# A change to a kernel

A Trainium2 kernel in Tile. Each change is traced through the code before it is run; then its result is given, and at the end why.

## The inputs

From the reference program:

~~~python
D_MODEL = 1024
BATCH = 1
SEQ = 512
DEPTH = 1
CHUNK = 64
Q_BLOCK = 128
D_A = D_MODEL // 2
N_A = 64
H_A = D_A // N_A
LORA_W = max(32, int(round(1.8 * D_A ** 0.5 / 32)) * 32)
LORA_A = max(32, int(round(1.8 * D_A ** 0.5 / 32)) * 32)
LORA_G = max(32, int(round(0.6 * D_A ** 0.8 / 32)) * 32)
LNX_EPS = 64e-5
D_B = D_MODEL // 2
HD_B = 64
H_B = D_B // HD_B
D_FF = ((8 * D_MODEL // 3 + 255) // 256) * 256
RMS_EPS = 1e-6
SHIFT_COLS = 3 * D_A + LORA_W + LORA_A + LORA_G
FOX_COLS = 3 * D_B + H_B
IN_COLS = SHIFT_COLS + FOX_COLS + 2 * D_MODEL
kernel_name = "rwkv7_fox_gated_macaron_block"
_drawn_inputs = setup_inputs
def setup_inputs(seed: int = 0) -> dict:
    key = jax.random.key(seed)
    ks = jax.random.split(key, 28)
    L = DEPTH
    f32 = jnp.float32
    def nrm(k, shape, scale):
        return jax.random.normal(k, shape, f32) * scale
    def gain(k, shape):
        return 1.0 + 0.05 * jax.random.normal(k, shape, f32)
    return {
        "x": nrm(ks[0], (BATCH, SEQ, D_MODEL), 1.0),
        "ffn1_norm": gain(ks[1], (L, D_MODEL)),
        "ffn1_w1": nrm(ks[2], (L, D_MODEL, D_FF), D_MODEL ** -0.5),
        "ffn1_w3": nrm(ks[3], (L, D_MODEL, D_FF), D_MODEL ** -0.5),
        "ffn1_w2": nrm(ks[4], (L, D_FF, D_MODEL), D_FF ** -0.5),
        "mix_norm": gain(ks[5], (L, D_MODEL)),
        "w_in": nrm(ks[6], (L, D_MODEL, IN_COLS), D_MODEL ** -0.5),
        "shift_mu": jax.random.uniform(ks[7], (L, SHIFT_COLS), f32),
        "rwkv_w0": jax.random.uniform(ks[8], (L, D_A), f32, -6.5, -1.5),
        "rwkv_w_up": nrm(ks[9], (L, LORA_W, D_A), 0.5 * LORA_W ** -0.5),
        "rwkv_a0": nrm(ks[10], (L, D_A), 0.1),
        "rwkv_a_up": nrm(ks[11], (L, LORA_A, D_A), LORA_A ** -0.5),
        "rwkv_g_up": nrm(ks[12], (L, LORA_G, D_A), LORA_G ** -0.5),
        "rwkv_k_k": 0.85 + 0.05 * jax.random.normal(ks[13], (L, D_A), f32),
        "rwkv_k_a": gain(ks[14], (L, D_A)),
        "rwkv_r_k": nrm(ks[15], (L, H_A, N_A), 0.1),
        "rwkv_lnx_g": gain(ks[16], (L, D_A)),
        "rwkv_lnx_b": nrm(ks[17], (L, D_A), 0.02),
        "rwkv_proj": nrm(ks[18], (L, D_A, D_MODEL), D_A ** -0.5),
        "fox_f_bias": 2.0 + 0.5 * jax.random.normal(ks[19], (L, H_B), f32),
        "fox_q_norm": gain(ks[20], (L, HD_B)),
        "fox_k_norm": gain(ks[21], (L, HD_B)),
        "fox_proj": nrm(ks[22], (L, D_B, D_MODEL), D_B ** -0.5),
        "w_out": nrm(ks[23], (L, D_MODEL, D_MODEL), D_MODEL ** -0.5),
        "ffn2_norm": gain(ks[24], (L, D_MODEL)),
        "ffn2_w1": nrm(ks[25], (L, D_MODEL, D_FF), D_MODEL ** -0.5),
        "ffn2_w3": nrm(ks[26], (L, D_MODEL, D_FF), D_MODEL ** -0.5),
        "ffn2_w2": nrm(ks[27], (L, D_FF, D_MODEL), D_FF ** -0.5),
        "final_norm": gain(jax.random.fold_in(key, 99), (D_MODEL,)),
    }
def setup_inputs(seed=0):
    import zlib
    import numpy as np
    out = dict(_drawn_inputs(seed))
    spreads = {}
    factors = {'rwkv_w_up': 8.0,
     'rwkv_a0': 5.371,
     'rwkv_k_k': 4.188,
     'rwkv_k_a': 3.855,
     'rwkv_lnx_g': 4.191,
     'rwkv_lnx_b': 8.0,
     'fox_q_norm': 7.86,
     'fox_k_norm': 8.0,
     'ffn2_norm': 3.047}
    for name, (base, spread) in spreads.items():
        noise = np.random.default_rng([zlib.crc32(name.encode()), seed]).standard_normal(out[name].shape)
        drawn = base * np.exp(spread * noise) if base else spread * noise
        out[name] = __import__('jax').numpy.asarray(drawn.astype(out[name].dtype))
    for name, factor in factors.items():
        out[name] = (out[name] * factor).astype(out[name].dtype)
    return out
~~~

## The kernel

This version passes the check below. Parts that the changes do not touch are left out, as marked.

~~~python
import math
from contextlib import ExitStack
import concourse.bass as bass
import concourse.tile as tile
from concourse import mybir
from concourse.masks import make_identity
from concourse._compat import with_exitstack
F32 = mybir.dt.float32
F32R = mybir.dt.float32r
BF16 = mybir.dt.bfloat16
AF = mybir.ActivationFunctionType
ALU = mybir.AluOpType
AX = mybir.AxisListType
PSUM = bass.MemoryType.PSUM
DRAM = bass.MemoryType.DRAM
P = 128
T = 512
D = 1024
# ... lines 19 to 24 stand in the diff
NC = T // C
NB = T // P
RMS_EPS = 1e-6
LNX_EPS = 64e-5
DEC = math.exp(-0.5)
# ... lines 30 to 33 left out
PAR_N = 69
# ... lines 35 to 37 left out
COL_Q = COL_W + 160
COL_KF = COL_Q + 512
COL_VF = COL_KF + 512
COL_F = COL_VF + 512
COL_GA = COL_F + 8
# ... lines 43 to 50 left out
):
    nc = tc.nc
    dve, act, pool, pe = nc.vector, nc.scalar, nc.gpsimd, nc.tensor
    cp = ctx.enter_context(tc.tile_pool(name="cp", bufs=1))
    xp = ctx.enter_context(tc.tile_pool(name="xp", bufs=1))
    wp = ctx.enter_context(tc.tile_pool(name="wp", bufs=2))
    tp = ctx.enter_context(tc.tile_pool(name="tp", bufs=4))
    pm = ctx.enter_context(tc.tile_pool(name="pm", bufs=2, space=PSUM))
    pr = ctx.enter_context(tc.tile_pool(name="pr", bufs=3, space=PSUM))
    pf = ctx.enter_context(tc.tile_pool(name="pf", bufs=3, space=PSUM))
    dp = ctx.enter_context(tc.tile_pool(name="dp", bufs=1, space=DRAM))
    def bank(name, pool_=None):
        pool_ = pool_ or pm
        return pool_.tile([P, T], F32, tag="b", name=name)
    def tmp(name, shape=(P, T), dt=F32, tag="t", **kw):
        return tp.tile(list(shape), dt, tag=tag, name=name, **kw)
    ident = cp.tile([P, P], F32, name="ident")
# ... lines 68 to 74 left out
    ones = onesr[:].bitcast(F32)
# ... lines 76 to 83 left out
    epsr = cp.tile([P, 1], F32, name="epsr")
# ... lines 85 to 91 left out
    def load_raw(aps, kt, n, raw=None, keep=False):
        if raw is None:
            raw = wp.tile([P, kt, n], F32, tag="raw", name="raw", bufs=4)
        for c0, src in aps:
            got = nc.sync.dma_start(raw[:, :, c0:c0 + src.shape[1]],
                                    src.rearrange("(k p) c -> p k c", p=P))
            if keep:
                tc.keep_in_program_order(got)
        return raw
    duos = {}
# ... lines 102 to 107 left out
    def split_w(raw, kt, n, eng=None, own=None):
        if own is None:
            hi = wp.tile([P, kt, n], F32R, tag="whi", name="whi", bufs=2)
            lo = wp.tile([P, kt, n], F32R, tag="wlo", name="wlo", bufs=2)
# ... lines 112 to 116 left out
        marks["rest"] = (eng or dve).tensor_tensor(lo[:], raw[:], hi[:].bitcast(F32), op=ALU.subtract)
        return hi, lo
    def load_w(aps, kt, n, eng=None, own=None, keep=False):
        return split_w(load_raw(aps, kt, n, keep=keep), kt, n, eng, own)
    def mm3(ps, whi, wlo, xhi, xlo, first, last, keep=False, chain=False):
        for n, (w, x_) in enumerate(((whi, xhi), (whi, xlo), (wlo, xhi))):
            mm = pe.matmul(ps, w, x_, start=first and n == 0, stop=last and n == 2, skip_group_check=chain)
            if keep:
                tc.keep_in_program_order(mm)
        return mm
# ... lines 127 to 132 left out
        hi, lo = tmp("shi", dt=F32R), tmp("slo", dt=F32R)
# ... lines 134 to 137 left out
        for i, part in enumerate(parts):
# ... lines 139 to 142 left out
    def split(dst_hi, dst_lo, src, hi_eng="act"):
        cast = act.copy(dst_hi, src) if hi_eng == "act" else dve.tensor_copy(dst_hi, src)
        marks["part"] = dve.tensor_tensor(dst_lo, src, dst_hi.bitcast(F32), op=ALU.subtract)
# ... lines 146 to 151 left out
    rtp = xctx.enter_context(tc.tile_pool(name="xr1", bufs=1, side="right"))
    xT = [rtp.tile([P, T], F32, name=f"xT{c}", tag=f"xT{c}") for c in range(KD)]
# ... lines 154 to 158 left out
        def scale(s, c, eng=None):
# ... lines 160 to 168 left out
        def square(s, c, eng=None):
            if s.n == 0:
                s.acc = xp.tile([P, T], F32, tag="acc", name="acc", bufs=2)
                act.activation(s.acc[:], xT[c][:], AF.Square)
            else:
                sq = tmp("sq")
                act.activation(sq[:], xT[c][:], AF.Square)
                if s.n < KD - 1:
                    s.tail = (eng or pool).tensor_tensor(s.acc[:], s.acc[:], sq[:], op=ALU.add)
                else:
                    s.last = sq
            s.n += 1
        def add(s, c):
            s.scale(c)
            s.square(c)
# ... lines 184 to 189 left out
        def root(s):
            ln = tmp("rln")
            ln_act(ln[:], s.ps[:], bias=epsr[:, 0:1], scale=1.0 / D)
            s.rstd = xp.tile([P, T], F32, tag="rstd", name="rstd")
            act.activation(s.rstd[:], ln[:], AF.Exp, scale=-0.5)
        def finish(s):
            s.gather()
            s.sums()
            s.root()
        def cols(s, ps, whi, wlo, m, holes=(), ks=range(KD)):
# ... lines 200 to 211 left out
    for _ in range(8):
# ... lines 213 to 216 left out
    nrm = Norm(PAR_FFN1)
    with tc.tile_pool(name="x0", bufs=1) as x0:
        keep = tc.keep_in_program_order
        xin = [x0.tile([P, NB, D // 4], F32, name=f"xin{g}") for g in range(4)]
        own = [[x0.tile([P, 4, P], F32R, name=f"first{i}{w}") for i in "hl"] for w in range(4)]
# ... lines 222 to 229 left out
        first = [bank(f"f{i}") for i in range(2)]
# ... lines 231 to 235 left out
        def copy(c):
            keep(act.copy(xT[c][:], xtps[c][:]))
        def part(c, lo, eng=dve):
            if not lo:
                nrm.hi[c], nrm.lo[c] = [room(i, c, f"x{i}{c}") for i in "hl"]
            hi, g = nrm.hi[c], pc(nrm.gain + c)
            if lo:
                keep(dve.scalar_tensor_tensor(nrm.lo[c][:], xT[c][:], g, hi[:].bitcast(F32), op0=ALU.mult, op1=ALU.subtract))
            elif eng is act:
                keep(act.activation(hi[:], xT[c][:], AF.Copy, scale=g))
            else:
                keep(dve.tensor_scalar(hi[:], xT[c][:], g, None, op0=ALU.mult))
# ... lines 248 to 252 left out
        def product(w, k, n):
            wt = own[2 * w + k // 4][n // 2][:, k % 4, :]
            x_ = (nrm.hi[k], nrm.lo[k], nrm.hi[k])[n]
            return keep(pe.matmul(first[w][:], wt, x_[:], start=k == 0 and n == 0, stop=k == KD - 1 and n == 2))
        turn(0)
        turn(1)
        for _ in range(4):
# ... lines 260 to 323 left out
        first.append([i.ins for i in (hi3, lo3, done)])
# ... lines 325 to 329 left out
    rows = place(3, "rows")[0:PAR_N, 0:P]
    loraw = place(2, "loraw")
    q0, q1, q2 = slice(0, 32), slice(32, 64), slice(64, 96)
    def f32(ap):
        return ap.bitcast(F32)
# ... lines 335 to 385 left out
    def over(t, y):
        return t.rearrange("p (a b) -> p a b", a=2) if len(y.shape) == 3 else t
    class Seven:
        def __init__(s, nrm, w1, w3, hp, store, place, own, area, both, half, out):
            s.nrm, s.w, s.hp, s.store, s.place = nrm, (w1, w3), hp, store, place
            s.area, s.out = area, out
            s.S = area[:, 0:4 * T].rearrange("p (b n) -> p b n", n=T)
            s.bh, s.bl = [both[:, i * 2 * T:(i + 1) * 2 * T] for i in range(2)]
# ... lines 394 to 399 stand in the diff
            x, g, H = xT, s.nrm.gain, T // 2
            tags = s.tags[8 * n:8 * n + 8]
            e1, e2, e3, e4 = [s.S[:, i] for i in range(4)]
            ks = [(2 * n + i, slice(i * H, (i + 1) * H)) for i in range(2)]
            for k, c in ks:
                dve.tensor_tensor(e1[:, c], x[k][:, 0:H], x[k][:, H:T], op=ALU.subtract)
                act.activation(e3[:, c], x[k + 4][:, H:T], AF.Copy, scale=pc(g + k + 4))
                act.activation(e1[:, c], e1[:, c], AF.Copy, scale=pc(g + k))
            for k, c in ks:
                dve.scalar_tensor_tensor(e2[:, c], x[k + 4][:, H:T], pc(g + k + 4), e1[:, c], op0=ALU.mult, op1=ALU.add)
# ... lines 410 to 416 stand in the diff
                else:
                    act.copy(hi[:], e)
                dve.scalar_tensor_tensor(lo[:], e, sign, f32(hi[:]), op0=ALU.mult, op1=ALU.subtract)
                s.E[i].append((hi, lo))
        def x(s, what, k):
            H = T // 2
            if what[0] == "E":
                return [t[:, (k % 2) * H:(k % 2 + 1) * H] for t in s.E[int(what[1]) - 1][k // 2]]
# ... lines 425 to 430 stand in the diff
        def cast(s, dst, src):
            keep(act.copy(dst, src))
        def rest(s, dst, src, hi):
# ... lines 434 to 441 stand in the diff
            def none():
                pass
            at = [[] for _ in range(7 if kind == "S" else 4)]
            r = s.load(j + 1)
            new = {}
            if nxt == "S":
                A11, A12, A21, A22 = [s.flat(r[i], 4 * h, 4 * h + 4) for i in range(2) for h in range(2)]
                S2, S3, S1, S4 = [s.S[:, i] for i in range(4)]
                def one():
                    s.add(S1, A21, A22)
                def two():
                    s.add(S2, S1, A11)
                def three():
                    s.add(S3, A11, A21)
# ... lines 456 to 469 left out
                def lc():
                    s.rest(s.flat(new["c"][1], 0, 8), s.area[:, 2 * T:4 * T], s.flat(new["c"][0], 0, 8))
                def cd():
                    s.cast(s.dh, A22)
                def ld():
# ... lines 475 to 486 stand in the diff
            a_, sa, h = tmp("fa"), tmp("fs"), tmp("fh")
            H = T // 2
            h0, h1 = slice(0, H), slice(H, T)
            rstd = s.nrm.rstd
# ... lines 491 to 510 left out
                def c22():
                    s.add(b_[:, h1], b_[:, h0], A)
# ... lines 513 to 549 left out
            else:
# ... lines 551 to 568 left out
                    s.carry = [[hcast, hrest], [], []]
                def slot(n):
                    wh, wl = tiles[n // 2]
                    ps = (pa, pb)[n // 2]
                    for k in range(4 * (n % 2), 4 * (n % 2) + 4):
# ... lines 574 to 580 stand in the diff
            for c in s.carry:
# ... lines 582 to 595 stand in the diff
                        got.append(duos[i, j - 19][:, :, T // 2:T])
                        continue
                    pool_, tag = (rtp, f"{seven['stream']}{n}") if 0 <= n < KD else (hp, f"h{i}{j}")
                    if j == 18 and during:
                        pool_, tag = vtp, f"vt{'hl'.index(i)}"
                    got.append(pool_.tile([P, T], F32R, name=f"h{i}{j}", tag=tag)[:])
# ... lines 602 to 605 left out
            def unpark():
                for c in range(KD):
                    xT[c] = hp.tile([P, T], F32, name=f"xP{c}", tag=f"e{c}")
                    nc.gpsimd.dma_start(xT[c][:], xpark[c])
            def evacuate():
                while done:
# ... lines 612 to 622 left out
                    hi, lo = place_h(j)
                    dve.tensor_copy(hi, h[:])
                    rest = dve.tensor_tensor(lo, h[:], f32(hi), op=ALU.subtract)
                    store(hi, lo)
                    if sv:
# ... lines 628 to 638 stand in the diff
                        sv.last()
                        if seven["after"]:
                            seven["after"]()
                    continue
                early = j == 1 and first
                if j == 0 and first:
                    pa, pb, behind = first
                else:
# ... lines 647 to 649 left out
                    got = sv.ready.pop(j)["p"] if sv and j in sv.ready else (None, None)
# ... lines 651 to 670 left out
                if nrm.rstd is not None:
                    evacuate()
                for n in range(2):
                    if sv and j == seven["sums"][n]:
                        with ExitStack() as order:
# ... lines 676 to 683 stand in the diff
                with tc.issue_after(pin.ins):
                    during[KF]()
            ready = sv.ready.pop(KF)["p"]
            H = T // 2
            halves_ = slice(0, H), slice(H, T)
            TE = [[], [], [], []]
# ... lines 690 to 705 left out
                        hi, lo = [hp.tile([P, T], F32R, name=f"t{i}{t}", tag=f"h{t}{18 + i}")[:] for t in "hl"]
# ... lines 707 to 715 left out
            def pair_of(m):
# ... lines 717 to 763 left out
                def early(i):
                    if i == 0:
                        dve.tensor_tensor(a_[:], a_[:], nrm.rstd[:], op=ALU.mult)
                        dve.scalar_tensor_tensor(xT[m][:], a_[:], 0.5, xT[m][:], op0=ALU.mult, op1=ALU.add)
                    else:
                        v, h1 = b_[:, halves_[1]], halves_[1]
                        dve.tensor_tensor(v, v, nrm.rstd[:, h1], op=ALU.mult)
                        dve.scalar_tensor_tensor(xT[m + 1][:, h1], v, 0.5, xT[m + 1][:, h1], op0=ALU.mult, op1=ALU.add)
# ... lines 772 to 787 left out
                else:
                    cut(0, 16, 6, False)
                    cut(1, 16, 6, False)
                    during["mid"]()
                    cut(0, 8, 8, True)
                    during["last"]()
# ... lines 794 to 800 stand in the diff
                    continue
                ps = bank("pd")
                n = 0
                for k0, kn in cuts if m < KD - 1 else (cuts[2], *cuts[0:2]):
                    wh, wl = ready.pop(0) if ready else load_w([(0, w2[0][k0 * P:(k0 + kn) * P, m * P:(m + 1) * P])], kn, P)
# ... lines 806 to 811 left out
                if sv:
                    o = tmp("fo")
                    dve.tensor_tensor(o[:], ps[:], nrm.rstd[:], op=ALU.mult)
                dve.scalar_tensor_tensor(xT[m][:], o[:], 0.5, xT[m][:], op0=ALU.mult, op1=ALU.add)
                if during and m == 1:
# ... lines 817 to 842 stand in the diff
        nc.gpsimd.dma_start(xsave[c], xT[c][:])
        if c >= 6:
            mix.scale(c)
        mix.square(c, dve)
    def low_ends():
# ... lines 848 to 859 left out
        return (hp.tile([P, 4 * T], F32, name="wsum")[:], hp.tile([P, 4 * T], F32R, name="wtwo")[:],
                hp.tile([P, D], F32R, name="wone")[:], tmp("gate")[:])
    ffn(nrm, ffn1_w1, ffn1_w3, ffn1_w2, mix_add, {2: load_params, KF: low_ends, "mid": mid_ends, "last": last_ends}, first,
        seven={"fast": range(5, 22), "from": 4, "to": 22, "sums": (1, 2), "own": 4, "stream": "xT", "places": early_places, "after": None})
    W = w_in[0]
    def win(c0, n=P):
        return [(0, W[:, c0:c0 + n])]
    nrm2 = Norm(PAR_FFN2)
    with ExitStack() as mx:
        rp = mx.enter_context(tc.tile_pool(name="rp", bufs=1))
        sctx = ExitStack()
        sp = sctx.enter_context(tc.tile_pool(name="sp", bufs=1))
# ... lines 872 to 912 left out
        def normed(ps, rows=P):
# ... lines 914 to 945 left out
        t2 = pctx.enter_context(tc.tile_pool(name="t2", bufs=1, side="right"))
# ... lines 947 to 956 left out
        def prep(name, p, n=T):
            if p % 2 == 0:
                return alt[name]
            t = t2.tile([P, n], F32, name=name, tag=name)
            return t[:]
# ... lines 962 to 975 left out
            g = xp.tile([P, T], F32, tag="acc", name="gs", bufs=2)
# ... lines 977 to 1070 left out
        t2 = fctx.enter_context(tc.tile_pool(name="fx", bufs=1, side="right"))
# ... lines 1072 to 1074 left out
        TT = t2.tile([P, 2 * T], F32, tag="pt", name="TT")
# ... lines 1076 to 1085 left out
        tw = nc.scalar.dma_start(Td[:], TT)
# ... lines 1087 to 1106 left out
        def square_of(p, n):
            o = qks[p][n][0]
            if p < NP // 2:
                dve.tensor_tensor(o[:], o[:], mix.rstd[:], op=ALU.mult)
            sq = tmp("qsq") if p else t2.tile([P, T], F32, name="qsq", tag=f"kb{n}")
            act.activation(sq[:], o[:], AF.Square)
            return halved(sq[:])
# ... lines 1114 to 1134 left out
        for kg, (wh, wl) in enumerate(vw):
# ... lines 1136 to 1178 left out
        keep = tc.keep_in_program_order
        vkept = []
        def stage_v(c, keep=keep):
# ... lines 1182 to 1197 left out
        def stage_b(c, keep=keep):
# ... lines 1199 to 1270 left out
            def turned(s):
                for q in range(2):
                    for k in range(s.w // P):
                        keep(pe.transpose(s.lps[q][:, k * P:(k + 1) * P], pts[:, q, k * P:(k + 1) * P], ident[:]))
# ... lines 1275 to 1299 left out
        ws = [split_w(raws.pop(0), KD, P)]
# ... lines 1301 to 1330 left out
                        g = xp.tile([P, T], F32, tag="acc", name="gs", bufs=2)
# ... lines 1332 to 1336 left out
        left = [KD * len(tasks)]
# ... lines 1338 to 1342 left out
        def square():
            if to_norm and not parted and not qks.get("open"):
                t = to_norm.pop(0)
                parted.append((*t, square_of(*t)))
# ... lines 1347 to 1350 left out
        for part in (stage_v, stage_b):
# ... lines 1352 to 1362 left out
        places = (1, 2, 3, 5, 6, 7, 9, 10, 11, 12, 13, 14)
# ... lines 1364 to 1370 left out
        def unit(n):
            return units[places.index(n)] if n in places else None
# ... lines 1373 to 1375 left out
        parted.extend((0, n, part) for n, part in enumerate(first_parts))
# ... lines 1377 to 1467 left out
        def proj_w(m, wt, own=None):
# ... lines 1469 to 1489 left out
        parts = [[t2.tile([P, T], F32R, tag=n, name=f"y{n}")[:] for n in ("klc0", "klc1")],
                 [t2.tile([P, T], F32R, tag=n, name=f"y{n}")[:] for n in ("kb1", "qb1")],
                 [vtp.tile([P, T], F32R, tag=f"vt{n}", name=f"yv{n}")[:] for n in (0, 1)],
                 [rp.tile([P, T], F32R, tag="la", name="yla")[:], vtp.tile([P, T], F32R, tag="vt2", name="yv2")[:]]]
# ... lines 1494 to 1504 left out
        ycs, sums, roots = [], [], []
# ... lines 1506 to 1573 left out
        rtp = ctx.enter_context(tc.tile_pool(name="xr2", bufs=1, side="right"))
# ... lines 1575 to 1589 left out
        for m in range(KD):
            wh, wl = load_w([(0, w_out[0][:, m * P:(m + 1) * P])], KD, P)
            ps = bank("pw")
            for k in range(KD):
                mm3(ps[:], wh[:, k, :], wl[:, k, :], ms[k][0], ms[k][1], k == 0, k == KD - 1, m < 3)
            dve.scalar_tensor_tensor(xT[m][:], ps[:], 0.5, xT[m][:], op0=ALU.mult, op1=ALU.add)
# ... lines 1596 to 1652 stand in the diff
        'w_out', 'ffn2_norm', 'ffn2_w1', 'ffn2_w3', 'ffn2_w2', 'final_norm']
def kernel(**inputs):
    import numpy as np
    import concourse.bacc as bacc
    from concourse.bass_utils import run_bass_kernel_spmd
    nc = bacc.Bacc("TRN2", target_bir_lowering=False, num_devices=1, dynamic_dma_scratch_size=8192)
    arrays, args = {}, []
    for name in _INS:
        a = np.ascontiguousarray(inputs[name])
        arrays[f"in_{name}_dram"] = a
        args.append(nc.dram_tensor(f"in_{name}_dram", a.shape, mybir.dt.from_np(a.dtype), kind="ExternalInput").ap())
# ... lines 1664 to 1668 left out
~~~

## The check

Each version is built for the chip and then run in the instruction-level simulator with its race detector on. The run must end, and the outputs must be finite and agree with the reference within bounds. A version can fail by a data race, a semaphore race, a deadlock, NaN or inf, wrong values, a read of memory that it has not written, or a refusal by the build. The simulator fills memory that was never written with NaN and refuses most reads of bytes that still belong to an earlier tile. Tile gives a tile its slot at its first write; tiles of one tag take their slots in the order in which the code first writes them, while other ready work may be reordered; a deadlock over slots is found when the kernel is built.

## Change 1, to the kernel above

~~~diff
--- before.py
+++ after.py
@@ -19,6 +19,7 @@
 KD = D // P
 DFF = 2816
 KF = DFF // P
+KS = 10
 DA = 512
 NP = DA // P
 C = 32
@@ -394,6 +395,7 @@
             s.dh, s.dl = [half[:, i * T:(i + 1) * T] for i in range(2)]
             s.tags = [f"e{j}" for j in range(2 * own)] + [f"h{i}{j}" for j in range(KF - 8 + own, KF) for i in "hl"]
             s.E = [[], [], [], []]
+            s.hooks, s.w2_units, s.first_raw = {}, False, None
             s.ready = {}
             s.carry = [[], [], []]
         def sums(s, n):
@@ -410,7 +412,11 @@
                 dve.scalar_tensor_tensor(e3[:, c], x[k][:, H:T], pc(g + k), e3[:, c], op0=ALU.mult, op1=ALU.subtract)
                 dve.scalar_tensor_tensor(e4[:, c], x[k + 4][:, 0:H], pc(g + k + 4), e2[:, c], op0=ALU.mult, op1=ALU.subtract)
             for i, e in enumerate((e1, e2, e3, e4)):
-                hi, lo = [s.hp.tile([P, T], F32R, name=f"e{i}{n}{t}", tag=tags[2 * i + j]) for j, t in enumerate("hl")]
+                if s.w2_units and (i, n) != (3, 1):
+                    both = s.hp.tile([P, 2, T], F32R, name=f"e{i}{n}", tag=f"E{i}{n}")
+                    hi, lo = both[:, 0], both[:, 1]
+                else:
+                    hi, lo = [s.hp.tile([P, T], F32R, name=f"e{i}{n}{t}", tag=tags[2 * i + j])[:] for j, t in enumerate("hl")]
                 sign = -1.0 if i else 1.0
                 if i:
                     act.activation(hi[:], e, AF.Copy, scale=-1.0)
@@ -425,6 +431,9 @@
             k, t = k + 4 * (what[1] == "2"), int(what[2]) - 1
             return [p[k][:, t * H:(t + 1) * H] for p in (s.nrm.hi, s.nrm.lo)]
         def load(s, j):
+            if j == KF and s.w2_units:
+                s.first_raw = [load_raw([(0, s.w2[0][u * 2 * P:(u + 1) * 2 * P, 0:T])], 2, T) for u in range(2)]
+                return s.first_raw
             if j == KF:
                 return [load_raw([(0, s.w2[0][k0 * P:(k0 + 8) * P, 0:P])], 8, P) for k0 in (0, 8)]
             return [load_raw([(0, w[0][:, j * P:(j + 1) * P])], KD, P) for w in s.w]
@@ -434,8 +443,8 @@
             keep(dve.tensor_tensor(dst, src, f32(hi), op=ALU.subtract))
         def flat(s, t, a, b):
             return t[:, a:b, :].rearrange("p k c -> p (k c)")
-        def pair(s):
-            return [wp.tile([P, KD, P], F32R, tag=t, name=t, bufs=2) for t in ("whi", "wlo")]
+        def pair(s, like=None):
+            return [wp.tile([P, KD, P] if like is None else list(like.shape), F32R, tag=t, name=t, bufs=2) for t in ("whi", "wlo")]
         def add(s, to, a, b):
             keep(dve.tensor_tensor(to, a, b, op=ALU.add))
         def run(s, j, kind, nxt):
@@ -475,12 +484,12 @@
                     s.rest(s.dl, A22, s.dh)
             else:
                 def first_():
-                    new["p"] = [s.pair()]
+                    new["p"] = [s.pair(r[0])]
                     s.cast(new["p"][0][0][:], r[0][:])
                 def l1():
                     s.rest(new["p"][0][1][:], r[0][:], new["p"][0][0][:])
                 def c2():
-                    new["p"].append(s.pair())
+                    new["p"].append(s.pair(r[1]))
                     s.cast(new["p"][1][0][:], r[1][:])
                 def l2():
                     s.rest(new["p"][1][1][:], r[1][:], new["p"][1][0][:])
@@ -574,7 +583,7 @@
                         mm3(ps[:], wh[:, k, :], wl[:, k, :], s.nrm.hi[k][:], s.nrm.lo[k][:], k == 0, k == KD - 1, True)
             for n in range(len(at)):
                 slot(n)
-                for do in at[n]:
+                for do in at[n] + s.hooks.pop((j, n), []):
                     do()
             s.ready[j + 1] = new
         def last(s):
@@ -582,14 +591,20 @@
                 for do in c:
                     do()
     keep = tc.keep_in_program_order
-    def ffn(nrm, w1, w3, w2, nxt, during=(), first=None, final=None, seven=None):
+    def ffn(nrm, w1, w3, w2, nxt, during=(), first=None, seven=None):
         with tc.tile_pool(name="hp", bufs=1) as hp:
             hh, hl, done = [], [], []
             def store(hi, lo):
                 hh.append(hi)
                 hl.append(lo)
+            by_tokens = seven and seven.get("tokens")
+            firsts = []
             def place_h(j):
                 got = []
+                if by_tokens and j < KS:
+                    if j == 0:
+                        firsts.append(hp.tile([P, KS, 2, T], F32R, name="h0"))
+                    return [firsts[0][:, j, i] for i in range(2)]
                 for i in "hl":
                     n = 2 * (j - 10) + (i == "l")
                     if j in (19, 20):
@@ -628,11 +643,15 @@
                         sv.end = [gate_, rest]
             Seven.w2 = w2
             sv = Seven(nrm, w1, w3, hp, store, place_h, seven["own"], *seven["places"](hp)) if seven else None
+            if by_tokens:
+                sv.w2_units = True
             for j in range(KF):
                 c0 = j * P
                 if sv and seven["from"] <= j < seven["to"]:
                     kinds = ["S" if i in seven["fast"] else "P" for i in (j, j + 1)]
                     if j == seven["from"]:
+                        if by_tokens:
+                            by_tokens.early(sv, nrm)
                         sv.ready[j] = {"p": [load_w([(0, w[0][:, c0:c0 + P])], KD, P) for w in (w1, w3)]}
                     sv.run(j, *kinds)
                     if j == seven["to"] - 1:
@@ -676,8 +695,11 @@
                             for i in sv.end if first else ():
                                 order.enter_context(tc.issue_after(i.ins))
                             sv.sums(n)
-                if sv and j == seven["sums"][1]:
+                if sv and j == seven["sums"][1] and not by_tokens:
                     park()
+            if by_tokens:
+                by_tokens.run(hh, hl, firsts[0], w2, hp)
+                return
             cuts = ((0, 8), (8, 8), (16, 6))
             unpark()
             if during:
@@ -794,7 +816,7 @@
                     end(0)
                     cut(1, 8, 8, True)
                     end(1)
-            for m in range(KD - (final is not None)):
+            for m in range(KD):
                 if during and m > 1:
                     if m % 2 == 0:
                         pair_of(m)
@@ -817,26 +839,6 @@
                     pend.append(m)
                 else:
                     nxt(m)
-            if final is not None:
-                m = KD - 1
-                quarters = ((0, 8, None), (16, 4, 4), (20, 2, 5), (8, 8, None))
-                ws = [load_w([(0, w2[0][k0 * P:(k0 + kn) * P, m * P:(m + 1) * P])], kn, P, own=own)
-                      for k0, kn, own in quarters]
-                for h in range(2):
-                    ps = bank("pd")
-                    cols = slice(h * T // 2, (h + 1) * T // 2)
-                    n = 0
-                    for (k0, kn, _), (wh, wl) in zip(quarters, ws):
-                        for k in range(k0, k0 + kn):
-                            yh, yl = [y[:, h] if len(y.shape) == 3 else y[:, cols] for y in (hh[k], hl[k])]
-                            mm3(ps[:, 0:T // 2], wh[:, k - k0, :], wl[:, k - k0, :], yh, yl, n == 0, n == KF - 1)
-                            n += 1
-                    o = ps[:, 0:T // 2]
-                    if sv:
-                        o = tmp("fo")[:, 0:T // 2]
-                        dve.tensor_tensor(o, ps[:, 0:T // 2], nrm.rstd[:, cols], op=ALU.mult)
-                    dve.scalar_tensor_tensor(xT[m][:, cols], o, 0.5, xT[m][:, cols], op0=ALU.mult, op1=ALU.add)
-                    final(h)
     mix = Norm(PAR_MIX)
     xsave = dp.tile([KD, P, T], F32, name="xsave")
     def mix_add(c):
@@ -1596,57 +1598,337 @@
             nrm2.add(m)
         sctx.close()
     fp = ctx.enter_context(tc.tile_pool(name="fin", bufs=1, side="right"))
-    fin = {}
+    xtok = dp.tile([T, D], F32, name="xtok")
     def places(hp):
-        return (fp.tile([P, 4 * T], F32, name="wsum", tag="O0")[:], fp.tile([P, 4 * T], F32R, name="wtwo", tag="O1")[:],
-                fp.tile([P, D], F32R, name="wone", tag="fg")[:],
+        wide = fp.tile([P, 4 * T], F32, name="wsum", tag="O0")[:], fp.tile([P, 4 * T], F32R, name="wtwo", tag="O1")[:]
+        tokens.small = fp.tile([P, 32], F32, name="small", tag="fr")
+        return (*wide, fp.tile([P, D], F32R, name="wone", tag="fg")[:],
                 fp.tile([P, T], F32, name="gate", tag="sq7")[:])
-    def after():
-        fin["fg"] = fp.tile([P, D], F32, name="fg", tag="fg")
-        nc.gpsimd.dma_start(fin["fg"][:], final_norm.unsqueeze(0).broadcast_to([P, D]))
-        fin["O"] = [fp.tile([P, NB, D // 2], F32, name=f"O{i}", tag=f"O{i}") for i in range(2)]
-        fin["acc"] = fp.tile([P, T], F32, name="facc", tag="facc")
-        fin["sq7"] = fp.tile([P, T], F32, name="sq7", tag="sq7")
-        fin["fr"] = fp.tile([P, P], F32, name="fr", tag="fr")
-    def tokens(m, b0, nb):
-        ps = pr.tile([P, nb, P], F32, tag="b", name="ot")
-        for b in range(nb):
-            pe.transpose(ps[:, b, :], xT[m][:, (b0 + b) * P:(b0 + b + 1) * P], ident[:])
-        ms_ = slice(m * P, (m + 1) * P)
-        dve.tensor_tensor(fin["O"][m // 4][:, b0:b0 + nb, m % 4 * P:(m % 4 + 1) * P], ps[:], fin["fg"][:, ms_].unsqueeze(1).broadcast_to([P, nb, P]), op=ALU.mult)
-    def almost(m):
-        if m == 0:
-            tc.keep_in_program_order(act.preload_act_table_set("natural_log_exp_and_others"))
-            act.activation(fin["acc"][:], xT[m][:], AF.Square)
-        else:
-            sq = tmp("osq")
-            act.activation(sq[:], xT[m][:], AF.Square)
-            pool.tensor_tensor(fin["acc"][:], fin["acc"][:], sq[:], op=ALU.add)
-        tokens(m, 0, NB)
-    def final(h):
-        m, b0 = KD - 1, 2 * h
-        hs = slice(b0 * P, (b0 + 2) * P)
-        act.activation(fin["sq7"][:, hs], xT[m][:, hs], AF.Square)
-        ps = bank("os", pf)
-        def add(t, st):
-            for b in (b0, b0 + 1):
-                keep(pe.matmul(ps[:, b:b + 1], t[:, b * P:(b + 1) * P], ones[:, 0:1], start=st and b == b0, stop=not st, skip_group_check=True))
-        add(fin["acc"], True)
-        tokens(m, b0, 2)
-        add(fin["sq7"], False)
-        r = fin["fr"][:, b0:b0 + 2]
-        act.activation(r, ps[:, b0:b0 + 2], AF.Ln, bias=epsr[:, 0:1], scale=1.0 / D)
-        act.activation(r, r, AF.Exp, scale=-0.5)
-        w = D // 4
-        for b, c, at, n, e in ((b0, 0, 0, w, dve), (b0 + 1, 1, 0, 2 * w, act), (b0, 0, w, w, dve), (b0, 1, 0, 2 * w, dve), (b0 + 1, 0, 0, 2 * w, dve)):
-            o = fin["O"][c][:, b, at:at + n]
-            if e is act:
-                act.activation(o, o, AF.Copy, scale=fin["fr"][:, b:b + 1])
-            else:
-                dve.tensor_scalar(o, o, fin["fr"][:, b:b + 1], None, op0=ALU.mult)
-            nc.sync.dma_start(out[0, b * P:(b + 1) * P, c * 512 + at:c * 512 + at + n], o)
-    ffn(nrm2, ffn2_w1, ffn2_w3, ffn2_w2, almost, final=final,
-        seven={"fast": range(2, 22), "from": 1, "to": 22, "sums": (0, 0), "own": 5, "stream": "xS", "places": places, "after": after})
+    class ByTokens:
+        H = T // 2
+        def early(s, sv, nrm):
+            s.sv, s.nrm = sv, nrm
+            def scales():
+                ps = bank("rst", pr)
+                for b in range(NB):
+                    keep(pe.transpose(ps[:, b * P:(b + 1) * P], nrm.rstd[:, b * P:(b + 1) * P], ident[:]))
+                keep(act.activation(s.small[:, 0:NB], ps[:, 0:T:P], AF.Copy, scale=0.5))
+                keep(act.activation(s.small[:, 24:24 + NB], ps[:, 0:T:P], AF.Copy, scale=-0.5))
+            def turned(c):
+                ps = pr.tile([P, NB, P], F32, tag="b", name="xt")
+                for b in range(NB):
+                    keep(pe.transpose(ps[:, b, :], xT[c][:, b * P:(b + 1) * P], ident[:]))
+                o = xp.tile([P, NB, P], F32, tag="acc", name="xo", bufs=2)
+                keep(act.copy(o[:], ps[:]))
+                nc.gpsimd.dma_start(xtok[:, c * P:(c + 1) * P].rearrange("(b p) c -> p b c", p=P), o[:])
+            sv.hooks[2, 1] = [scales]
+            for c in range(KD):
+                sv.hooks[c + 2, 3] = [lambda c=c: turned(c)]
+        def run(s, hh, hl, h, w2, hp):
+            H, sc, NU = s.H, s.small, KS // 2
+            neg = sc[:, 24:24 + NB]
+            def part(k0, c):
+                return w2[0][k0 * P:(k0 + 2) * P, c * T:(c + 1) * T].rearrange("(k p) c -> p k c", p=P)
+            def unit(tag, dt=F32, name="wu"):
+                return hp.tile([P, 2, T], dt, name=name, tag=tag)[:]
+            def fetch(tag, k0, c):
+                to = unit(tag)
+                keep(nc.sync.dma_start(to, part(k0, c)))
+                return to
+            def onto(to, src):
+                keep(nc.gpsimd.dma_start(to, src, accum_op=ALU.add))
+            def token(y, t):
+                return y[:, t // 2, t % 2 * P:(t % 2 + 1) * P] if len(y.shape) == 3 else y[:, t * P:(t + 1) * P]
+            def mm(ps, a, b, start=False, stop=False):
+                keep(pe.matmul(ps[:], a, b, start=start, stop=stop, skip_group_check=True))
+            def two(to, a, b, op=ALU.subtract):
+                keep(dve.tensor_tensor(to, a, b, op=op))
+            def three(to, ps, f, b, op=ALU.add):
+                keep(dve.scalar_tensor_tensor(to, ps, f, b, op0=ALU.mult, op1=op))
+            chain = [t[:] for t in s.sv.first_raw]
+            for u in (2, 3):
+                chain.append(wp.tile([P, 2, T], F32, tag="raw", name="raw", bufs=4)[:])
+                keep(nc.sync.dma_start(chain[u], part(2 * u, 0)))
+            chain.append(fetch("E10", 8, 0))
+            X, Y = [bank(f"tx{a}", pr) for a in range(2)], [bank("ty0", pr), bank("ty1")]
+            Z, W = [bank("tz0"), bank("tz1", pf)], [bank(f"tw{a}", pf) for a in range(2)]
+            bank_of = [[Y[0], Z[0]], [Y[1], Z[1]], [X[0], W[0]], [X[1], W[1]]]
+            def single(tag, name):
+                return xp.tile([P, 2, H], F32, name=name, tag=tag)[:]
+            S2, S4 = [fp.tile([P, 8, H], F32, name=f"s{i}", tag=f"O{i}") for i in range(2)]
+            S2, S4 = [[S[:, 2 * u:2 * u + 2] for u in range(4)] + [tmp("s", [P, 2, H])[:]] for S in (S2, S4)]
+            S3 = [xp.tile([P, 2, H], F32, name="s3", tag="acc", bufs=2)[:] for _ in range(2)]
+            S3 += [fp.tile([P, 2, H], F32, name="s3", tag="sq7")[:], single("rstd", "s3"), tmp("s3", [P, 2, H])[:]]
+            R = [None] * NU
+            def wa(u):
+                R[u] = [[t[:, k] for k in range(2)] + [t] for t in (unit("E00", name="ra"), unit("E01", name="rb"))]
+                ks = slice(2 * u, 2 * u + 2)
+                two(R[u][0][2], f32(h[:, ks, 0]), f32(h[:, ks, 1]), ALU.add)
+            def wb(u):
+                for k in range(2):
+                    kk = KS + 2 * u + k
+                    to = R[u][1][k]
+                    two(over(to, hh[kk]), f32(hh[kk]), f32(hl[kk]), ALU.add)
+            def sent(u):
+                R[u] = [[xp.tile([P, T], F32, name=f"r{n}{i}", tag=f"x{i}{5 + n}")[:] for i in "hl"] for n in range(2)]
+                for n in range(2):
+                    for k in range(2):
+                        kk = n * KS + 2 * u + k
+                        keep(nc.sync.dma_start(over(R[u][n][k], hh[kk]), f32(hh[kk])))
+            def joined(u):
+                for n in range(2):
+                    for k in range(2):
+                        kk = n * KS + 2 * u + k
+                        onto(over(R[u][n][k], hh[kk]), f32(hl[kk]))
+            def each(u, to, a, b, op=ALU.subtract):
+                if len(R[u][0]) == 3:
+                    two(to[2], a[2], b[2], op)
+                else:
+                    for k in range(2):
+                        two(to[k], a[k], b[k], op)
+            def rows(ts, c0):
+                return [t[..., c0:c0 + H] for t in ts]
+            def whole3(t):
+                return [t[:, 0], t[:, 1], t]
+            def s1(u):
+                a21, a22 = rows(R[u][0], H), rows(R[u][1], H)
+                each(u, a22, a21, a22)
+            def cast(u):
+                to, v = h[:, 2 * u:2 * u + 2, 0, H:T], rows(R[u][1], H)
+                if len(v) == 3:
+                    keep(act.copy(to, v[2]))
+                else:
+                    for k in range(2):
+                        keep(act.copy(to[:, k], v[k]))
+            def rest(u):
+                hi, lo = [h[:, 2 * u:2 * u + 2, i, H:T] for i in range(2)]
+                each(u, whole3(lo), rows(R[u][1], H), whole3(f32(hi)))
+            def s2(u):
+                each(u, whole3(S2[u]), rows(R[u][1], H), rows(R[u][0], 0))
+            def s3(u):
+                each(u, whole3(S3[u]), rows(R[u][0], 0), rows(R[u][0], H))
+            def s4(u):
+                each(u, whole3(S4[u]), rows(R[u][1], 0), whole3(S2[u]), ALU.add)
+            spots = [[duos[i, d][:, :, 0:H] for i in "hl"] for d in range(2)]
+            spots.append([xp.tile([P, 2, H], F32R, tag=f"x{i}7", name=f"sp{i}")[:] for i in "hl"])
+            turn = [0]
+            def parts(src):
+                hi, lo = spots[turn[0] % 3]
+                turn[0] += 1
+                keep(act.copy(hi, src))
+                two(lo, src, f32(hi))
+                return lambda k, a: [t[:, k, a * P:(a + 1) * P] for t in (hi, lo)]
+            def plain_h(k0, t0):
+                return lambda k, a: [token(y[k0 + k], t0 + a) for y in (hh, hl)]
+            wide = [(t[0][:], t[1][:]) for t in s.sv.ready.pop(KF)["p"]]
+            def prep(src):
+                if len(wide) % 3 == 2:
+                    hi, lo = fp.tile([P, 2, T], F32R, name="whi", tag="fg")[:], unit("E30", F32R, "wlo")
+                else:
+                    hi, lo = [wp.tile([P, 2, T], F32R, tag=t, name=t, bufs=2)[:] for t in ("whi", "wlo")]
+                keep(act.copy(hi, src))
+                two(lo, src, f32(hi))
+                wide.append((hi, lo))
+            def seventh(n, banks, left, start=False):
+                hi, lo = wide[n]
+                ks = [(k, a) for k in range(2) for a in range(2)]
+                for k, a in ks:
+                    yh, yl = left(k, a)
+                    mm(banks[a], yh, hi[:, k], start and k == 0)
+                    mm(banks[a], yl, hi[:, k])
+                for k, a in ks:
+                    mm(banks[a], left(k, a)[0], lo[:, k])
+            def plainly(n, k0, c, ts, start=False, stop=False):
+                hi, lo = wide[n]
+                for k in range(2):
+                    for t in ts:
+                        mm(bank_of[t][c], token(hh[k0 + k], t), hi[:, k], start and k == 0)
+                        mm(bank_of[t][c], token(hl[k0 + k], t), hi[:, k])
+                for k in range(2):
+                    for t in ts:
+                        mm(bank_of[t][c], token(hh[k0 + k], t), lo[:, k], stop=stop and k == 1)
+            def snap(ps, name, t0):
+                got = []
+                for a in range(2):
+                    o = xp.tile([P, T], F32, name=f"{name}{a}", tag=f"x{'hl'[a]}{dict(x0=4, up=5, m5=6)[name]}")[:]
+                    keep(act.activation(o, ps[a][:], AF.Copy, scale=sc[:, t0 + a:t0 + a + 1]))
+                    got.append(o)
+                return got
+            K2, KP = KS, 2 * KS
+            b21 = [fetch(t, K2 + 2 * u, 0) for u, t in enumerate(("E11", "E20", "E21"))]
+            order = [("M1", u) for u in range(NU)] + [("M2", u) for u in range(NU)] + [("F", 0), ("F", 1)]
+            order += [("M5", 0), ("M5", 1), ("M5", 2), ("M5", 3), ("M6", 0), ("M6", 1), ("M6", 2), ("M6", 3), ("M5", 4), ("M6", 4)]
+            order += [(m, u) for m in ("M3", "M7") for u in range(NU)] + [("L", 1)] + [("M4", u) for u in range(NU)] + [("L", 0)]
+            later = {}
+            made = {}
+            def source(m, u):
+                if m in ("M1", "M5", "M6", "M4"):
+                    return chain[u]
+                if m == "M2":
+                    return b21[u]
+                if m in ("M3", "M7"):
+                    return made["b22", u]
+                return made[m, u]
+            def ready(n):
+                m, u = order[n]
+                if m in ("M6", "M3", "M7"):
+                    made["left", m, u] = parts({"M6": S2, "M3": S4, "M7": S3}[m][u])
+                if n > 1:
+                    prep(source(m, u))
+                if m == "M1":
+                    onto(chain[u], part(2 * u, 1))
+                if m == "M5":
+                    onto(chain[u], part(K2 + 2 * u, 1))
+                if m == "M3":
+                    onto(made["b22", u], part(2 * u, 1))
+                    if u == NU - 1:
+                        for v in range(NU):
+                            onto(chain[v], part(K2 + 2 * v, 0))
+            def product(n):
+                m, u = order[n]
+                if m == "M1":
+                    seventh(n, X, plain_h(2 * u, 0), u == 0)
+                elif m == "M2":
+                    seventh(n, Y, plain_h(K2 + 2 * u, 0), u == 0)
+                elif m == "F":
+                    plainly(n, KP, u, (2, 3) if u else (0, 1), u == 1)
+                elif m == "M5":
+                    seventh(n, Z, plain_h(2 * u, 2), u == 0)
+                elif m in ("M6", "M7"):
+                    seventh(n, X, made["left", m, u])
+                elif m == "M3":
+                    seventh(n, Z, made["left", m, u])
+                elif m == "M4":
+                    seventh(n, X, plain_h(K2 + 2 * u, 2))
+                elif u == 1:
+                    plainly(n, KP, 1, (0, 1))
+            def load(key, tag, k0, c):
+                made[key] = fetch(tag, k0, c)
+            def b22(u, tag):
+                load(("b22", u), tag, K2 + 2 * u, 1)
+            def first_snap():
+                made["x0"] = snap(X, "x0", 0)
+            def fifth_snap():
+                made["m5"] = snap(Z, "m5", 2)
+            def sixth_snap():
+                made["up"] = snap(X, "up", 0)
+            def c11():
+                for a in range(2):
+                    three(made["x0"][a], Y[a][:], sc[:, a:a + 1], made["x0"][a])
+            def c22(ps, f):
+                for a in range(2):
+                    three(made["m5"][a], ps[a][:], f[:, 2 + a:3 + a], made["m5"][a])
+            def c12():
+                for a in range(2):
+                    three(made["up"][a], Z[a][:], sc[:, a:a + 1], made["up"][a], ALU.subtract)
+            def residual(name, t0, c):
+                for a in range(2):
+                    onto(made[name][a], xtok[(t0 + a) * P:(t0 + a + 1) * P, c * T:(c + 1) * T])
+            def square(src, t, n):
+                q = sc[:, 4 + 3 * t + n:5 + 3 * t + n]
+                keep(act.activation(tmp("junk")[:, 0:src.shape[-1]], src, AF.Square, accum_out=q))
+                return q
+            def biased(t, q):
+                keep(dve.tensor_scalar(sc[:, 16 + t:17 + t], q, 1.0 / D, RMS_EPS, op0=ALU.mult, op1=ALU.add))
+            def root(t, q):
+                r = sc[:, 20 + t:21 + t]
+                keep(act.activation(r, q, AF.Ln, bias=sc[:, 16 + t:17 + t], scale=1.0 / D))
+                keep(act.activation(r, r, AF.Exp, scale=-0.5))
+            def gains():
+                made["fg"] = hp.tile([P, D], F32, name="fgain", tag="E11")[:]
+                keep(nc.gpsimd.dma_start(made["fg"], final_norm.unsqueeze(0).broadcast_to([P, D])))
+                made["y"] = wp.tile([P, 2, T], F32, tag="raw", name="yt", bufs=4)[:]
+                keep(nc.sync.dma_start(made["y"], xtok[2 * P:T, 0:T].rearrange("(t p) c -> p t c", p=P)))
+            def measure(t):
+                q = square(made["x0"][t], t, 0)
+                made["q", t] = square(made["up"][t], t, 1)
+                biased(t, q)
+            def store(t, c, src):
+                keep(nc.sync.dma_start(out[0, t * P:(t + 1) * P, c * T:(c + 1) * T], src))
+            def finish(t):
+                for c, src in ((0, made["x0"][t]), (1, made["up"][t])):
+                    three(src, src, sc[:, 20 + t:21 + t], made["fg"][:, c * T:(c + 1) * T], ALU.mult)
+                    store(t, c, src)
+            def others():
+                for a in range(2):
+                    biased(2 + a, square(made["m5"][a], 2 + a, 0))
+                    two(made["m5"][a], made["m5"][a], made["fg"][:, T:D], ALU.mult)
+            act_set = lambda: keep(act.preload_act_table_set("natural_log_exp_and_others"))
+            plan = {
+                -1: [lambda: wa(0), lambda: wb(0)],
+                0: [lambda: s1(0)],
+                1: [lambda: cast(0), lambda: s2(0), lambda: s3(0)],
+                2: [lambda: s4(0), lambda: rest(0), lambda: b21.append(fetch("E11", K2 + 6, 0)), lambda: sent(4)],
+                3: [lambda: wa(1), lambda: b21.append(fetch("E20", K2 + 8, 0))],
+                4: [lambda: wb(1), lambda: load(("F", 0), "E21", KP, 0)],
+                5: [first_snap, lambda: s1(1), lambda: load(("F", 1), "E11", KP, 1)],
+                6: [lambda: cast(1), lambda: s2(1), lambda: s3(1)],
+                7: [lambda: s4(1), lambda: rest(1), lambda: joined(4)],
+                8: [lambda: wa(2), lambda: b22(0, "E20")],
+                9: [lambda: wb(2), lambda: b22(1, "E21")],
+                10: [lambda: s1(2)],
+                11: [lambda: cast(2), lambda: rest(2), lambda: s2(2)],
+                12: [lambda: s3(2), lambda: s4(2), lambda: wa(3)],
+                13: [lambda: wb(3), lambda: s1(3)],
+                14: [lambda: cast(3), lambda: rest(3), lambda: b22(2, "E11")],
+                15: [lambda: s2(3), lambda: s3(3)],
+                16: [lambda: s4(3), lambda: b22(3, "E00"), lambda: b22(4, "E01")],
+                17: [lambda: s1(4), lambda: cast(4)],
+                18: [lambda: rest(4), lambda: s2(4)],
+                20: [lambda: s3(4), lambda: s4(4), fifth_snap],
+                21: [sixth_snap],
+                23: [c11],
+                25: [lambda: c22(W, sc)],
+                27: [lambda: load(("L", 1), "E20", KP, 1)],
+                29: [lambda: load(("L", 0), "E21", KP, 0), act_set],
+                31: [lambda: c22(X, neg)],
+                32: [c12, lambda: residual("x0", 0, 0), lambda: residual("up", 0, 1), lambda: residual("m5", 2, 1)],
+                33: [gains],
+                35: [lambda: measure(0), lambda: root(0, made["q", 0]), lambda: measure(1), lambda: root(1, made["q", 1])],
+                36: [lambda: finish(0), others],
+                37: [lambda: finish(1)],
+            }
+            for n in range(-1, len(order) - 1):
+                if n >= 0:
+                    product(n)
+                if n + 3 < len(order):
+                    ready(n + 3)
+                for do in plan.get(n, []):
+                    do()
+            hi, lo = wide[-1]
+            y, fg = made["y"], made["fg"]
+            for t in (2, 3):
+                to = X[t - 2]
+                for k in range(2):
+                    mm(to, token(hh[KP + k], t), hi[:, k])
+                    mm(to, token(hl[KP + k], t), hi[:, k])
+                for k in range(2):
+                    mm(to, token(hh[KP + k], t), lo[:, k], stop=k == 1)
+                v = y[:, t - 2]
+                pieces = [slice(0, T)] if t == 2 else [slice(0, H), slice(H, T)]
+                for n, cols in enumerate(pieces):
+                    three(v[:, cols], to[:, cols], sc[:, t:t + 1], v[:, cols])
+                    q = square(v[:, cols], t, 1 + n)
+                    if n + 1 < len(pieces):
+                        part_ = q
+                if t == 3:
+                    three(sc[:, 16 + t:17 + t], part_, 1.0 / D, sc[:, 16 + t:17 + t])
+                root(t, q)
+            for t in (2, 3):
+                two(y[:, t - 2], y[:, t - 2], fg[:, 0:T], ALU.mult)
+            for t in (2, 3):
+                r = sc[:, 20 + t:21 + t]
+                if t == 2:
+                    keep(act.activation(made["m5"][0], made["m5"][0], AF.Copy, scale=r))
+                    store(t, 1, made["m5"][0])
+                for c, src in ((0, y[:, t - 2]), (1, made["m5"][t - 2])):
+                    if (t, c) != (2, 1):
+                        keep(dve.tensor_scalar(src, src, r, None, op0=ALU.mult))
+                        store(t, c, src)
+    tokens = ByTokens()
+    ffn(nrm2, ffn2_w1, ffn2_w3, ffn2_w2, None,
+        seven={"fast": range(2, 22), "from": 1, "to": 22, "sums": (0, 0), "own": 5, "stream": "xS", "places": places, "after": None,
+               "tokens": tokens})
 _INS = ['x', 'ffn1_norm', 'ffn1_w1', 'ffn1_w3', 'ffn1_w2', 'mix_norm', 'w_in', 'shift_mu',
         'rwkv_w0', 'rwkv_w_up', 'rwkv_a0', 'rwkv_a_up', 'rwkv_g_up', 'rwkv_k_k', 'rwkv_k_a', 'rwkv_r_k',
         'rwkv_lnx_g', 'rwkv_lnx_b', 'rwkv_proj', 'fox_f_bias', 'fox_q_norm', 'fox_k_norm', 'fox_proj',
~~~

### Trace

1. The hunks in order.
- `KS = 10`.
- `Seven.__init__` gains `hooks`, `w2_units` and `first_raw`. `sums` puts the E tiles in paired tags `E{i}{n}`, except (3,1).
- `load(KF)` fetches two `[P,2,T]` units of w2. `pair(like)` reshapes whi/wlo. `run` calls the hooks.
- `ffn` loses `final` and stores h0..h9 in one tile `h0`. With `tokens` it skips `park` and returns through `by_tokens.run`.
- The tail (`almost`, `final`, `after`) is replaced by `ByTokens`: a seven-product scheme over two token halves, two column halves and two K halves, with k blocks 20 and 21 done plainly. It touches all eight PSUM banks and, among others, the tags raw, E*, O0/O1, fg, sq7, x*, acc, rstd and t, plus the DRAM tile `xtok`.

2. PSUM banks. X takes two of pr, Y one of pr and one of pm, Z one of pm and one of pf, and W two of pf. That is 3 + 2 + 3, exactly the pool bufs. Each group owns a whole bank. M1, M2, M5 and F1 pass `start` only at their first k, so each bank gets one bit-clearing matmul. The Trainium skill's PSUM page says the first matmul clears the bits and later ones add. Later products (F0 onto Y, M6 onto X, M3 onto Z) correctly omit it. Closed.

3. Numbering of `order`: M1 is 0–4, M2 is 5–9, F is 10 and 11, M5 u=0..3 is 12–15, M6 u=0..3 is 16–19, M5 u=4 is 20 and M6 u=4 is 21. M3 is 22–26, M7 is 27–31, L1 is 32, M4 is 33–37 and L0 is 38. The length is 39.

4. Is the algebra right if every update happens? The code wants S1 = A21−A22, S2 = S1−A11, S3 = A11−A21 and S4 = A12+S2. The right operands are B11, B21, B11+B12, B11+B12+B22, B22, B12+B22 and the sum of all four.
- X after M1, M6 and M7 is A21·B11 − A22(B11+B12+B22). M5 minus that is A21·B12 + A22·B22, which `c22(X, neg)` forms.
- X after M4 is A21·B11 + A22·B21.
- Z − `up` is A11·B12 + A12·B22.

The signs close.

5. Weight slots. `ready(n + 3)` prepares entry n+3 just after `product(n)`. The pairs rotate through two wp slots and the fg/E30 pair (`len(wide) % 3 == 2`). Entry 3 reuses entry 0's slot after `product(0)`, so the rotation fits a distance of three.

The fetch tags agree. E11 holds M2 u=0, read by `prep` in `ready(5)` at n=2, and is refetched in plan 2. E20 is read at n=3 and refetched in plan 3. E21 is read at n=4 and refetched in plan 4. E20 for b22(0) is last read by `ready(27)` at n=24 and is reloaded at 27. Closed.

6. x tags. `sent(4)` takes xh5, xl5, xh6 and xl6. R[4] is last read by `s4(4)` in plan 20. `fifth_snap` (tag 6) follows it there, and `sixth_snap` (tag 5) comes at 21. R[3] in E00/E01 is last read by `s4(3)` in plan 16, ahead of the two b22 loads in the same list. Closed.

7. Which calls of `ready` happen? The loop is `for n in range(-1, len(order) - 1)` with `ready(n + 3)`. The first trip has n=−1 and calls `ready(2)`. The only calls are in this loop, so `ready(0)` and `ready(1)` never run. For `prep` that is harmless: `if n > 1` skips it, and `wide` starts with two pairs.

The same function, however, also holds `if m == "M1": onto(chain[u], part(2 * u, 1))`. For u=0 and u=1 this never runs. `chain[0]` and `chain[1]` come from `first_raw`, loaded from columns `0:T` only, so they hold B11 alone. M5 then multiplies by B11 rather than B11+B12, and M6 and M4 also lack B12 for k blocks 0..3. In Z − `up` the A11·B12 term of those four blocks is lost, out of 22. That is a large finite error in the right half of tokens 0..255, certain on every schedule.

8. Are the left operands written before `parts` reads them? `ready` runs before `plan.get(n)` in each trip.
- M6 u=0 is entry 16: `ready(16)` at n=13, S2[0] written in plan 1. Good.
- M6 u=3 is entry 19: `ready(19)` at n=16, `s2(3)` in plan 15. Good by one trip.
- M6 u=4 is entry 21: `ready(21)` at n=18. It executes `parts(S2[4])`, whose first instruction is `keep(act.copy(hi, src))`. The writer is `18: [lambda: rest(4), lambda: s2(4)]`, run after `ready(21)` in that same trip.

9. Does anything else write S2[4] first? S2[0..3] are slices of the `s0` tile in tag O0. S2[4] is `tmp("s", [P, 2, H])[:]`, a separate tile of tag "t". Only `s2` names it for writing, and `s4(4)` in plan 20 reads it. `sent` and `joined` write R[4], not S2[4]. So the copy and the following `two(lo, src, f32(hi))` read a tile with no earlier write. The scheduler cannot repair this: in traced order the write comes after the read, so the dependency runs read before write. The tile has no slot at that point. The bytes are either never written or belong to an earlier "t" tile.

10. The remaining left operands. S4[4] and S3[4] are written in plan 20. M3 u=4 is entry 26, read at n=23, and M7 u=4 is entry 31, read at n=28. M5 u=4 is entry 20 and reads `h` directly in `product(20)`, after `rest(4)` in plan 18. Only S2[4] is early.

11. The tail. `gains` takes a raw slot at 33, after the last read of `chain[0]` by `ready(33)` at n=30. `residual` adds to x0, up and m5 at 32, after their DVE updates at 23, 32 and 31. The accumulating DMAs are issued from GpSimd, as the DMA page of the Trainium skill requires, and each has one destination tile. The scale columns used by `neg`, 24..27, are written by `scales`. `xtok` is filled by the hooks at j = 2..9, well before `residual`. No new fault here.

12. Weighing. Two faults hold on every schedule: the missing B12 update in two units (wrong values at the end) and the read of S2[4] before its only write. The second is met first, since the build or the simulator meets it at entry 21 while values are compared only after the run. The forecast is a read of memory that was never written.

Verdict before the run: it reads memory that it has not written, or goes out of bounds (chance of passing: 3 in 100).

### Result

The version read memory that it had not written, or went out of bounds.

~~~text
RuntimeError: Attempt to read data for sbuf tensor s_10842 (id: 1211) accessed memory that's potentially conflicting with
  - fh_10590 (line 67, id: 1190)
~~~

## Trying a fix

Steps 8 and 9 found this: `s_10842` is `S2[4]`, read by entry 21's `parts`; `fh_10590` is an earlier tile of tag `t`, whose bytes it meets. `s2(4)` must run one trip earlier. Step 7's skipped `ready(0)` and `ready(1)` are mended too.

~~~diff
--- before.py
+++ after.py
@@ -1874,6 +1874,6 @@
                 15: [lambda: s2(3), lambda: s3(3)],
                 16: [lambda: s4(3), lambda: b22(3, "E00"), lambda: b22(4, "E01")],
-                17: [lambda: s1(4), lambda: cast(4)],
-                18: [lambda: rest(4), lambda: s2(4)],
+                17: [lambda: s1(4), lambda: cast(4), lambda: s2(4)],
+                18: [lambda: rest(4)],
                 20: [lambda: s3(4), lambda: s4(4), fifth_snap],
                 21: [sixth_snap],
@@ -1889,5 +1889,5 @@
                 37: [lambda: finish(1)],
             }
-            for n in range(-1, len(order) - 1):
+            for n in range(-3, len(order) - 1):
                 if n >= 0:
                     product(n)
~~~

`s2(4)` needs only `s1(4)` and `R[4]`, both ready in plan 17, and now precedes `ready(21)` at n=18. Starting at -3 adds only `ready(0)` and `ready(1)`, whose additions reach `chain[0]` and `chain[1]` long before `ready(12)`; there is no product or plan at -3 and -2. No new tile is made. The remaining risk is a fault in the long new tail that the early stop hid, such as a race or an unsupported access. Chance of passing: 66 in 100.

The patched version passed the check.

The pass confirms that the two hunks together suffice; neither was run alone, so the loop hunk is not proven by itself, and the patched version was not run on a chip. The patch cures the fault and gives up nothing of the change. "`s2(4)` must run one trip earlier" is too strong: a call in trip 18 ahead of `ready(21)` would also write `S2[4]` in time.

## Why change 1 failed

The deciding rule comes from the checker's rules and the order of the calls: a tile must be written before a read of it is traced, or the read takes bytes that were never written or belong to an earlier tile. In the removed `final` branch the products took `yh` and `yl` as views of `hh[k]` and `hl[k]`, which were stored beforehand.

A chip would be harmed by the code's own order: M6 would multiply stale bytes for k blocks 8 and 9. This was not run.

The trace in hindsight. Steps 8 and 9 decided it, and they hold. The recount agrees on the 39 entries, trips 13, 16, 18, 23 and 28, the eight banks and the slot reloads.

Step 7's second fault is real in the code. The patched version lacks it, because its loop starts at -3 and so calls `ready(0)` and `ready(1)`. Step 7 names only the right half of tokens 0..255. By the algebra, tokens 256..511 also go wrong, in both column halves, through B12 terms that no longer cancel. No result tests this: the first run stopped at the earlier read, and the patched version has both cures.

To carry over. In a hand-pipelined loop that prepares entry n+3 and then runs a list of producers, compare the trip of each operand's write with the trip of its read, and in an equal trip the order of the two calls. Check also which entries the lookahead never prepares.
